# FFN hidden-activation transposes for the middle chunks moved from TensorE through PSUM to VectorE 32×32 block transposes through SBUF, with the semaphore that announces them

A Trainium2 kernel in raw Bass, reviewed for correctness before it was run.

## The reference

~~~python
import math
import jax, jax.numpy as jnp
from jax import lax
import numpy as np
D_MODEL = 1024
BATCH = 1
SEQ = 256
DEPTH = 2
CONV_WIDTH = D_MODEL // 2
CONV_HEAD_DIM = 64
N_CONV_HEADS = CONV_WIDTH // CONV_HEAD_DIM
CONV_K = 3
SSM_WIDTH = D_MODEL - CONV_WIDTH
SSM_GROUP = 16
SSM_GROUPS = SSM_WIDTH // SSM_GROUP
SSM_STATE = 64
MIX_WIDTH = CONV_WIDTH + SSM_WIDTH
IN_COLS = 3 * CONV_WIDTH + SSM_WIDTH
D_FF = ((8 * D_MODEL // 3 + 127) // 128) * 128
PLE_DIM = 256
EPS = 1e-6
DT_MIN = 1e-3
DT_MAX = 1e-1
kernel_name = "hymba_style_conv_s5_macaron_trunk"
def rmsnorm(x, g):
    xf = x.astype(jnp.float32)
    xf = xf * lax.rsqrt(jnp.mean(xf * xf, axis=-1, keepdims=True) + EPS)
    return (xf * g.astype(jnp.float32)).astype(x.dtype)
def swiglu(u, w_gate, w_up, w_down):
    return (jax.nn.silu(u @ w_gate) * (u @ w_up)) @ w_down
def short_conv_group(z_b, z_c, z_v, conv_w, conv_b):
    v = z_c * z_v
    rhs = conv_w.astype(v.dtype)[:, None, :]
    y = lax.conv_general_dilated(
        v, rhs, window_strides=(1,), padding=[(CONV_K - 1, 0)],
        dimension_numbers=("NWC", "WIO", "NWC"), feature_group_count=CONV_WIDTH)
    return z_b * (y + conv_b.astype(v.dtype))
def s5_group(u_s, A_re, A_im, B_re, B_im, C_re, C_im, D, log_dt, glu_w, glu_b):
    f32 = jnp.float32
    bsz, L, _ = u_s.shape
    u = u_s.astype(f32).reshape(bsz, L, SSM_GROUPS, SSM_GROUP)
    ar, ai = A_re.astype(f32), A_im.astype(f32)
    dt = jnp.exp(log_dt.astype(f32))[:, None]
    mag = jnp.exp(ar * dt)
    ph = ai * dt
    lb_re, lb_im = mag * jnp.cos(ph), mag * jnp.sin(ph)
    nr, ni = lb_re - 1.0, lb_im
    den = ar * ar + ai * ai
    f_re = (nr * ar + ni * ai) / den
    f_im = (ni * ar - nr * ai) / den
    br, bi = B_re.astype(f32), B_im.astype(f32)
    bb_re = f_re[..., None] * br - f_im[..., None] * bi
    bb_im = f_re[..., None] * bi + f_im[..., None] * br
    bu_re = jnp.einsum("blgh,gph->blgp", u, bb_re)
    bu_im = jnp.einsum("blgh,gph->blgp", u, bb_im)
    a_re = jnp.broadcast_to(lb_re[None, None], (1, L, SSM_GROUPS, SSM_STATE))
    a_im = jnp.broadcast_to(lb_im[None, None], (1, L, SSM_GROUPS, SSM_STATE))
    def combine(e1, e2):
        a1r, a1i, b1r, b1i = e1
        a2r, a2i, b2r, b2i = e2
        return (a1r * a2r - a1i * a2i,
                a1r * a2i + a1i * a2r,
                a2r * b1r - a2i * b1i + b2r,
                a2r * b1i + a2i * b1r + b2i)
    _, _, h_re, h_im = lax.associative_scan(combine, (a_re, a_im, bu_re, bu_im), axis=1)
    y = (jnp.einsum("blgp,ghp->blgh", h_re, C_re.astype(f32))
         - jnp.einsum("blgp,ghp->blgh", h_im, C_im.astype(f32))
         + D.astype(f32) * u)
    y = y.reshape(bsz, L, SSM_WIDTH)
    zg = jax.nn.gelu(y)
    out = zg * jax.nn.sigmoid(zg @ glu_w.astype(f32) + glu_b.astype(f32))
    return out.astype(u_s.dtype)
def setup_inputs(seed: int = 0) -> dict:
    key = jax.random.key(seed)
    ks = iter(jax.random.split(key, 40))
    nrm = lambda shape, s: jax.random.normal(next(ks), shape, jnp.float32) * s
    gain = lambda shape: 1.0 + nrm(shape, 0.02)
    n = jnp.arange(SSM_STATE, dtype=jnp.float32)
    log_dt = jax.random.uniform(next(ks), (DEPTH, SSM_GROUPS), jnp.float32,
                                math.log(DT_MIN), math.log(DT_MAX))
    return {
        "x": nrm((BATCH, SEQ, D_MODEL), 1.0),
        "p": nrm((DEPTH, BATCH, SEQ, PLE_DIM), 1.0),
        "ffn1_norm": gain((DEPTH, D_MODEL)),
        "ffn1_w_gate": nrm((DEPTH, D_MODEL, D_FF), D_MODEL ** -0.5),
        "ffn1_w_up": nrm((DEPTH, D_MODEL, D_FF), D_MODEL ** -0.5),
        "ffn1_w_down": nrm((DEPTH, D_FF, D_MODEL), D_FF ** -0.5),
        "mix_norm": gain((DEPTH, D_MODEL)),
        "w_in": nrm((DEPTH, D_MODEL, IN_COLS), D_MODEL ** -0.5),
        "conv_w": nrm((DEPTH, CONV_K, CONV_WIDTH), CONV_K ** -0.5),
        "conv_b": nrm((DEPTH, CONV_WIDTH), 0.02),
        "ssm_A_re": -0.5 + nrm((DEPTH, SSM_GROUPS, SSM_STATE), 0.01),
        "ssm_A_im": math.pi * n + nrm((DEPTH, SSM_GROUPS, SSM_STATE), 0.01),
        "ssm_B_re": nrm((DEPTH, SSM_GROUPS, SSM_STATE, SSM_GROUP), (2 * SSM_GROUP) ** -0.5),
        "ssm_B_im": nrm((DEPTH, SSM_GROUPS, SSM_STATE, SSM_GROUP), (2 * SSM_GROUP) ** -0.5),
        "ssm_C_re": nrm((DEPTH, SSM_GROUPS, SSM_GROUP, SSM_STATE), (2 * SSM_STATE) ** -0.5),
        "ssm_C_im": nrm((DEPTH, SSM_GROUPS, SSM_GROUP, SSM_STATE), (2 * SSM_STATE) ** -0.5),
        "ssm_D": nrm((DEPTH, SSM_GROUPS, SSM_GROUP), 1.0),
        "ssm_log_dt": log_dt,
        "glu_w": nrm((DEPTH, SSM_WIDTH, SSM_WIDTH), SSM_WIDTH ** -0.5),
        "glu_b": nrm((DEPTH, SSM_WIDTH), 0.02),
        "conv_out_norm": gain((DEPTH, CONV_WIDTH)),
        "ssm_out_norm": gain((DEPTH, SSM_WIDTH)),
        "w_out": nrm((DEPTH, MIX_WIDTH, D_MODEL), MIX_WIDTH ** -0.5),
        "ffn2_norm": gain((DEPTH, D_MODEL)),
        "ffn2_w_gate": nrm((DEPTH, D_MODEL, D_FF), D_MODEL ** -0.5),
        "ffn2_w_up": nrm((DEPTH, D_MODEL, D_FF), D_MODEL ** -0.5),
        "ffn2_w_down": nrm((DEPTH, D_FF, D_MODEL), D_FF ** -0.5),
        "ple_norm": gain((DEPTH, D_MODEL)),
        "ple_w_gate": nrm((DEPTH, D_MODEL, D_MODEL), D_MODEL ** -0.5),
        "ple_w_proj": nrm((DEPTH, PLE_DIM, D_MODEL), PLE_DIM ** -0.5),
        "final_norm": gain((D_MODEL,)),
    }
def reference(x, p, ffn1_norm, ffn1_w_gate, ffn1_w_up, ffn1_w_down, mix_norm, w_in,
              conv_w, conv_b, ssm_A_re, ssm_A_im, ssm_B_re, ssm_B_im, ssm_C_re, ssm_C_im,
              ssm_D, ssm_log_dt, glu_w, glu_b, conv_out_norm, ssm_out_norm, w_out,
              ffn2_norm, ffn2_w_gate, ffn2_w_up, ffn2_w_down, ple_norm, ple_w_gate,
              ple_w_proj, final_norm):
    h = x
    for i in range(DEPTH):
        h = h + 0.5 * swiglu(rmsnorm(h, ffn1_norm[i]), ffn1_w_gate[i], ffn1_w_up[i], ffn1_w_down[i])
        z = rmsnorm(h, mix_norm[i]) @ w_in[i]
        z_b = z[..., :CONV_WIDTH]
        z_c = z[..., CONV_WIDTH:2 * CONV_WIDTH]
        z_v = z[..., 2 * CONV_WIDTH:3 * CONV_WIDTH]
        z_s = z[..., 3 * CONV_WIDTH:]
        y_a = short_conv_group(z_b, z_c, z_v, conv_w[i], conv_b[i])
        y_s = s5_group(z_s, ssm_A_re[i], ssm_A_im[i], ssm_B_re[i], ssm_B_im[i],
                       ssm_C_re[i], ssm_C_im[i], ssm_D[i], ssm_log_dt[i], glu_w[i], glu_b[i])
        y = jnp.concatenate([rmsnorm(y_a, conv_out_norm[i]), rmsnorm(y_s, ssm_out_norm[i])], axis=-1)
        h = h + y @ w_out[i]
        h = h + 0.5 * swiglu(rmsnorm(h, ffn2_norm[i]), ffn2_w_gate[i], ffn2_w_up[i], ffn2_w_down[i])
        gate = jax.nn.sigmoid(rmsnorm(h, ple_norm[i]) @ ple_w_gate[i])
        h = h + (p[i] @ ple_w_proj[i]) * gate
    return rmsnorm(h, final_norm)
_drawn_inputs = setup_inputs
def setup_inputs(seed=0):
    import zlib
    import numpy as np
    out = dict(_drawn_inputs(seed))
    spreads = {}
    factors = {'ffn1_norm': 4.585,
     'conv_b': 4.423,
     'ssm_A_re': 200.0,
     'glu_b': 8.0,
     'conv_out_norm': 19.386,
     'ssm_out_norm': 18.548,
     'ffn2_norm': 7.444,
     'ple_norm': 200.0,
     'final_norm': 21.328,
     'ssm_A_im': 29.952,
     'ssm_B_re': 40.648,
     'ssm_B_im': 41.416,
     'ssm_C_re': 40.936,
     'ssm_C_im': 41.152,
     'ssm_log_dt': 33.232}
    for name, (base, spread) in spreads.items():
        noise = np.random.default_rng([zlib.crc32(name.encode()), seed]).standard_normal(out[name].shape)
        drawn = base * np.exp(spread * noise) if base else spread * noise
        out[name] = __import__('jax').numpy.asarray(drawn.astype(out[name].dtype))
    for name, factor in factors.items():
        out[name] = (out[name] * factor).astype(out[name].dtype)
    return out
~~~

## The kernel before

This version passed the check below.

Parts that the change does not touch are left out, as marked.

~~~python
import math
from contextlib import ExitStack
import concourse.bass as bass
from concourse import mybir
F32 = mybir.dt.float32
F32R = mybir.dt.float32r
I32 = mybir.dt.int32
ALU = mybir.AluOpType
ACT = mybir.ActivationFunctionType
P = 128
D = 1024
SEQ = 256
DEPTH = 2
NT = SEQ // P
KD = D // P
CW = D // 2
NCH = CW // P
FF = 2816
FC = 256
NFC = FF // FC
PLE = 256
EPS = 1e-6
UNIT = 2048
SLOTS = 3
T = 4
NCK = SEQ // T
NB = 16
GRP = 16
ST = 64
U_FFN1 = 0
U_IN = U_FFN1 + 3 * NFC
U_GLU = U_IN + 8
U_WOUT_A0 = U_GLU + 1
U_WOUT_A1 = U_WOUT_A0 + 1
U_WOUT_S = U_WOUT_A1 + 1
U_FFN2 = U_WOUT_S + 2
U_PROJ = U_FFN2 + 3 * NFC
U_GATE = U_PROJ + 1
UNITS = U_GATE + 4
assert UNITS % SLOTS == 0 and UNITS == 84
IN_COLS = [1536, 1792, 512, 1024, 768, 1280, 0, 256]
V_NORM = [0, 8, 16, 24]
V_CW, V_CB, V_GB, V_GA, V_GS = 32, 44, 48, 52, 56
V_AR, V_AI, V_LDT, V_D = 60, 76, 96, 112
LOG2E = 1.4426950408889634
LN2_HI, LN2_LO = 0.693359375, -2.12194440e-4
ROUND = 12582912.0
# ... lines 48 to 50 left out
GELU_C = math.sqrt(2 / math.pi)
UA = 8
DVE_LINKS = 6
NPV = 13
NBC = 5
NB_B = 2
ACC = (2, 3, 4, 5)
SIDE_BANKS = (0, 1, 6, 7)
GLU_BANKS = (6, 7, 0, 1)
E_BANKS = (6, 7, 2, 3)
EA = (0, 2)
STAT = (256, 0)
TURNED = (2, 3, 7)
def trunk(nc, x, p, ffn1_norm, ffn1_w_gate, ffn1_w_up, ffn1_w_down, mix_norm, w_in, conv_w, conv_b,
          ssm_A_re, ssm_A_im, ssm_B_re, ssm_B_im, ssm_C_re, ssm_C_im, ssm_D, ssm_log_dt, glu_w, glu_b,
          conv_out_norm, ssm_out_norm, w_out, ffn2_norm, ffn2_w_gate, ffn2_w_up, ffn2_w_down,
          ple_norm, ple_w_gate, ple_w_proj, final_norm, out):
    with ExitStack() as ctx:
        def sb(name, shape, dt=F32):
            return ctx.enter_context(nc.sbuf_tensor(name, shape, dt))
        def sem(name):
            return ctx.enter_context(nc.semaphore(name))
        raw = sb("raw", [P, SLOTS, UNIT])
        wH = sb("wH", [P, SLOTS, UNIT], F32R)
        wL = sb("wL", [P, SLOTS, UNIT], F32R)
        xres = sb("xres", [P, NT, D])
        uH = sb("uH", [P, KD, SEQ], F32R)
        uL = sb("uL", [P, KD, SEQ], F32R)
        tg = sb("tg", [P, 2, 512])
        hTH = sb("hTH", [P, 2, SEQ], F32R)
        hTL = sb("hTL", [P, 2, SEQ], F32R)
        pTH = sb("pTH", [P, 2, SEQ], F32R)
        pTL = sb("pTL", [P, 2, SEQ], F32R)
        pvec = sb("pvec", [P, P])
        pvT = sb("pvT", [P, DEPTH, P])
        ldt = sb("ldt", [P, 2])
        hgb = sb("hgb", [P, NCH])
        pnat = sb("pnat", [P, NT, PLE])
        ident = sb("ident", [P, P])
        ones = sb("ones", [P, P])
        ssq = sb("ssq", [P, NT])
        ssqf = sb("ssqf", [P, 4])
        ms = sb("ms", [P, NT])
        rs = sb("rs", [P, NT])
        ms_y = sb("ms_y", [P, 2, NT])
        rs_y = sb("rs_y", [P, 2, NT])
        mhalf = sb("mhalf", [P, NB])
        mone = sb("mone", [P, NB])
        prm = sb("prm", [P, 28, NB])
        prmi = sb("prmi", [P, NB], I32)
        bufB = sb("bufB", [P, 1024])
        sil = bufB[:, 0:512].rearrange("p (t c) -> p t c", t=NT)
        hid = bufB[:, 512:1024].rearrange("p (t c) -> p t c", t=NT)
        u4 = bufB[:, :].rearrange("p (b c) -> p b c", b=NB)
        bufA = sb("bufA", [P, 2048])
        pp = bufA[:, :].rearrange("p (t n) -> p t n", t=NT)
        us = bufA[:, 0:1024].rearrange("p (i n) -> p i n", i=NCH)
        usq = us.rearrange("p i (c s) -> p i c s", s=T)
        diag = bufA[:, 1024:1280].rearrange("p (t n) -> p t n", t=NT)
        rsb2 = tg[:, 0, 0:SEQ]
        sqy = bufA[:, 0:1024].rearrange("p (i n) -> p i n", i=NCH)
        t1 = bufA[:, 0:1024]
        cy = bufA[:, 1024:2048].rearrange("p (i n) -> p i n", i=NCH)
        vv = sb("vv", [P, NCH, SEQ + 2])
        ctmp = sb("ctmp", [P, SEQ])
        pvec0 = ctmp[:, 0:P]
        rsb = ctmp
        Gr = sb("Gr", [P, NB, T + 1, 32])
        Gi = sb("Gi", [P, NB, T + 1, 32])
        taps = sb("taps", [P, NB, P])
        kc = sb("kc", [P, NB, 32])
        dtmp = pnat[:].rearrange("p t d -> p (t d)").rearrange("p (b c) -> p b c", b=NB)
# ... lines 123 to 146 left out
        ps = ctx.enter_context(nc.psum_tensor("ps", [P, 8, 512], F32))
        kcf = kc[:].rearrange("p b c -> p (b c)")
        u4q = bufB[:, :].rearrange("p (i q c) -> p i q c", i=NCH, q=4)
        yq = ps[:, 6:8, :].rearrange("p h (k q c) -> p h q k c", k=T, q=4)
        zgq = zgT.rearrange("p (h e) (c k) -> p h k e c", h=2, k=T)
        thv = th.rearrange("p (i n) -> p i n", i=NCH)
        ld = [sem(f"ld{s}") for s in range(SLOTS)]
        first_ld, second_ld, b_ld = sem("first_ld"), sem("second_ld"), sem("b_ld")
        wh_done, wl_half, wl_done, wt_used = sem("wh_done"), sem("wl_half"), sem("wl_done"), sem("wt_used")
        x_ld = [sem(f"x_ld{t}") for t in range(NT)]
        vec0_ld, vec_ld, bc_ld, fin_ld, stored = (sem(n) for n in ("vec0_ld", "vec_ld", "bc_ld", "fin_ld", "stored"))
        consts = sem("consts")
        pv_full, pvt_ps, pvt_done = sem("pv_full"), sem("pvt_ps"), sem("pvt_done")
        pvt0_ps, pvt0_done = sem("pvt0_ps"), sem("pvt0_done")
        x_ready = sem("x_ready")
        xt_ps, tg_done, uh_done, ul_done = sem("xt_ps"), sem("tg_done"), sem("uh_done"), sem("ul_done")
        ssq_done, rs_done = sem("ssq_done"), sem("rs_done")
        gu_t0, sil_done, hid_done, down_t0 = sem("gu_t0"), sem("sil_done"), sem("hid_done"), sem("down_t0")
        ht_ps, hh_done, hl_done, acc_t0 = sem("ht_ps"), sem("hh_done"), sem("hl_done"), sem("acc_t0")
        ct_ps, ct_done, pt_ps, pth_done = sem("ct_ps"), sem("ct_done"), sem("pt_ps"), sem("pth_done")
        ptl_done, hgb_done = sem("ptl_done"), sem("hgb_done")
        ssm_ready, et_ps, et_done = sem("ssm_ready"), sem("et_ps"), sem("et_done")
        etd_done = sem("etd_done")
        kt_ps, kt_done = sem("kt_ps"), sem("kt_done")
        kc_ps, kc_done, kc_full, taps_done = sem("kc_ps"), sem("kc_done"), sem("kc_full"), sem("taps_done")
        rsx_done, ems_done, z_out, u4a_done, u4d_done = (
            sem("rsx_done"), sem("ems_done"), sem("z_out"), sem("u4a_done"), sem("u4d_done"))
        diag_done, rsb_ps, rsb_done, us_done = sem("diag_done"), sem("rsb_ps"), sem("rsb_done"), sem("us_done")
        c_out, cv_done = sem("c_out"), sem("cv_done")
        dl_ps, rot_in, scan_done, rot_out, s_done, y_ps = (
            sem("dl_ps"), sem("rot_in"), sem("scan_done"), sem("rot_out"), sem("s_done"), sem("y_ps"))
        convd_done, sq_done, sqs_done, st_ps, msy_done, rsy_done = (
            sem("convd_done"), sem("sq_done"), sem("sqs_done"), sem("st_ps"), sem("msy_done"),
            sem("rsy_done"))
        yh_done, yl_done, xa_done = sem("yh_done"), sem("yl_done"), sem("xa_done")
        ysq_done, cub_done, tanh_done, zg_done = sem("ysq_done"), sem("cub_done"), sem("tanh_done"), sem("zg_done")
        zt_ps, ze_done, zgh_done, zgl_done, s0_done = (
# ... lines 184 to 188 left out
        PER_SLOT = UNITS // SLOTS
        FFN_BASE = (U_FFN1, U_FFN2)
        def rs_at(l, m):
            return l * 3 + (1, None, 2, 3)[m]
        def norm_turn(l, m, q):
            return (0, 2, 1, 3)[q] if l + m == 0 else q
        def used(l, n):
            return l * UNITS + n + 1 + SLOTS
# ... lines 197 to 202 left out
        def _(sp):
# ... lines 204 to 210 left out
            def unit(l, n, slot, halves):
                sp.wait_ge(wl_done, l * UNITS + n + 1)
                sp.sem_inc(passed, 1)
                for dst, src in halves:
                    sp.dma_start(dst, src).then_inc(ld[slot], 16)
            def rows(slot, w2d, row):
                v = w2d[bass.ds(row, 2 * P), :].rearrange("(k p) n -> p k n", p=P)
# ... lines 218 to 222 left out
            def ffn(l, base, wg, wu, wd, then=None, later=None, middle=None, after=None):
# ... lines 224 to 230 left out
                for part in range(2):
                    slot = (base + part) % SLOTS
                    halves = gate_up(slot, wg, wu, 0, part)
                    if l == 0 and base + part < 2:
                        if part == 1:
                            sp.dma_start(xres[:, 1, :], x[0, P:2 * P, :]).then_inc(x_ld[1], 16)
                            for dst, src in halves:
                                sp.dma_start(dst[:, 0:2], src[:, 0:2]).then_inc(second_ld, 16)
                        halves = [(dst[:, 2:4], src[:, 2:4]) for dst, src in halves]
                    unit(l, base + part, slot, halves)
# ... lines 241 to 319 left out
        def _(act):
            nc.scalar.preload_act_table_set("silu_and_others")
            def split(l, n, slot, load, between=None):
# ... lines 323 to 328 left out
                for a in range(2):
# ... lines 330 to 333 left out
                    w = slice(a * UNIT // 2, (a + 1) * UNIT // 2)
                    nc.scalar.activation(wH[:, slot, w], raw[:, slot, w], ACT.Copy).then_inc(wh_done, 1)
            def split_at(l, n, between=None):
                split(l, n, n % SLOTS, n // SLOTS + 1, between)
# ... lines 338 to 352 left out
            def norm_H(l, m, q):
                t, h, turn = q // 2, q % 2, norm_turn(l, m, q)
                act.wait_ge(tg_done, l * 16 + (4 * m + turn + 1))
                nc.scalar.activation(uH[:, 4 * h:4 * h + 4, t * P:(t + 1) * P],
                                     tg[:, turn % 2, :].rearrange("p (k n) -> p k n", k=4),
                                     ACT.Copy).then_inc(uh_done, 1)
            def norm(l, m, first, second):
                split_at(l, first)
# ... lines 361 to 367 left out
            def mixer_norm(l):
# ... lines 369 to 372 left out
                act.wait_ge(kt_ps, l + 1)
                nc.scalar.activation(kcf, ps[:, 0, :], ACT.Copy).then_inc(kt_done, 1)
                norm_H(l, 1, 2)
                norm_H(l, 1, 3)
                squares(l, 1, 1)
                E_turned(l, 0, 0)
                act.wait_ge(kc_ps, l + 1)
                nc.scalar.activation(kcf, ps[:, 1, :], ACT.Copy).then_inc(kc_done, 1)
                E_turned(l, 0, 2)
                split_at(l, U_IN + 2)
                for t in range(NT):
                    act.wait_ge(rsx_done, l * 2 + (t + 1))
                    nc.scalar.activation(diag[:, t, :], ident[:], ACT.Copy, scale=rs[:, t:t + 1]).then_inc(diag_done, 1)
                act.wait_ge(rsb_ps, l + 1)
                nc.scalar.activation(rsb[:], ps[:, 4, 0:SEQ], ACT.Copy).then_inc(rsb_done, 1)
                act.wait_ge(ul_done, l * 16 + 8)
                nc.scalar.activation(rsb2, ps[:, 4, 0:SEQ], ACT.Square).then_inc(rsb_done, 1)
                E_turned(l, 1, 0)
                E_turned(l, 1, 2)
            def E_turned(l, r, b):
                if r == 0 and b == 0:
                    act.wait_ge(ssm_ready, l * 2 + 2)
                act.wait_ge(et_ps, l * 8 + (4 * r + b + 1))
                nc.scalar.activation((ETr, ETi)[r][:, 4 * b:4 * b + 4, :],
                                     ps[:, E_BANKS[b], :].rearrange("p (b c) -> p b c", b=4),
                                     ACT.Copy).then_inc(et_done, 1)
            def silus(l, f, i, unit_b, between=None):
                for t in range(NT):
                    if t == 1 and between:
                        between()
                    if t == 0:
                        act.wait_ge(gu_t0, l * (2 * NFC) + i + (f * NFC + 1))
                    else:
                        act.wait_ge(wt_used, used(l, unit_b))
                    nc.scalar.activation(sil[:, t, :], ps[:, t, 0:FC], ACT.Silu,
                                         scale=rs[:, t:t + 1]).then_inc(sil_done, 1)
            def hidden_H(l, f, i):
                act.wait_ge(ht_ps, l * (2 * NFC) + i + (f * NFC + 1))
                nc.scalar.activation(hTH[:], ps[:, 6, :].rearrange("p (k n) -> p k n", k=2),
                                     ACT.Copy).then_inc(hh_done, 1)
            def last_hidden_H(l, f):
                act.wait_ge(ht_ps, l * (2 * NFC) + (f + 1) * NFC)
                for t in range(NT):
                    if t == 0:
                        act.wait_ge(down_t0, l * 2 + (f + 1))
                    else:
                        act.wait_ge(wt_used, used(l, FFN_BASE[f] + 3 * NFC - 2))
                        act.wait_ge(hl_done, l * (2 * NFC + 2) + (f + 1) * (NFC + 1) - 1)
                    nc.scalar.activation(hTH[:, :, t * P:(t + 1) * P],
                                         ps[:, 6, :].rearrange("p (k n) -> p k n", k=2)[:, :, t * P:(t + 1) * P],
                                         ACT.Copy).then_inc(hh_done, 1)
            def vectors_turned(l, first):
                act.wait_ge(pvt_ps, l + 1)
                nc.scalar.activation(pvT[:, l, first:P], ps[:, 7, first:P], ACT.Copy).then_inc(pvt_done, 1)
            def c_turned(l, r):
                act.wait_ge(ct_ps, l * 2 + (r + 1))
                for g in range(2):
                    src = ps[64 * g:64 * g + 64, TURNED[r], :].rearrange("p (b g h) -> p b g h", b=NB, g=2)
                    nc.scalar.activation((cr, nci)[r][64 * g:64 * g + 64], src[:, :, g, :], ACT.Copy,
                                         scale=(1.0, -1.0)[r]).then_inc(ct_done, 1)
            def p_turned(l):
                act.wait_ge(pt_ps, l + 1)
                nc.scalar.activation(pTH[:], ps[:, TURNED[2], :].rearrange("p (k n) -> p k n", k=2),
                                     ACT.Copy).then_inc(pth_done, 1)
            def ffn(l, f):
                base = FFN_BASE[f]
# ... lines 439 to 443 left out
                if l + f == 0:
                    silus(0, 0, 0, 1, lambda: split_at(0, 2))
                    split_at(0, 3)
                else:
                    silus(l, f, 0, base + 1, between)
                if f == 1 and l + 1 < DEPTH:
                    vectors_turned(l + 1, 0)
                def step(i):
                    hidden_H(l, f, i - 1)
                    for part in range(3):
# ... lines 454 to 465 left out
            def split_y(l, k, gain):
# ... lines 467 to 476 left out
                if k == 1:
                    act.wait_ge(msy_done, l * 2 + 1)
                nc.scalar.activation(sqy, src, ACT.Square).then_inc(sq_done, 1)
            def mixer(l):
                def drive_in(h):
                    act.wait_ge(us_done, l * 2 + (h + 1))
                    for n in range(UA):
                        s, q = n % 4, n // 4
                        nc.scalar.activation(u4q[32 * s:32 * s + 32, 2 * h:2 * h + 2, q, :], usq[32 * q:32 * q + 32, 2 * h:2 * h + 2, :, s],
                                             ACT.Copy).then_inc(u4a_done, 1)
                def place_taps(k):
                    for s in range(T - k):
                        nc.scalar.activation(taps[32 * s:32 * s + 32, :, 32 * (s + k):32 * (s + k) + 32],
                                             kc[32 * (3 - k):32 * (3 - k) + 32], ACT.Copy).then_inc(taps_done, 1)
                def conv_first(i):
                    act.wait_ge(z_out, l * 4 + (i // 2 + 1))
# ... lines 493 to 502 left out
                def gelu_evac(h):
                    act.wait_ge(zt_ps, l * 2 + (h + 1))
                    nc.scalar.activation(zgq[:, h], ps[:, 2 + h, :].rearrange("p (k e c) -> p k e c", k=T, e=2),
                                         ACT.Copy, scale=0.5).then_inc(ze_done, 1)
                def gelu_H(h):
                    act.wait_ge(ze_done, l * 2 + (h + 1))
                    if h == 1:
                        act.wait_ge(wt_used, used(l, U_IN + 7))
                    dst = hTH[:] if h == 0 else uH[:, NCH + 2:NCH + 4, :]
                    nc.scalar.activation(dst, zgT[:, 2 * h:2 * h + 2, :], ACT.Copy).then_inc(zgh_done, 1)
                drive_in(0)
                split_at(l, U_IN + 3)
# ... lines 515 to 521 left out
                act.wait_ge(pvt_done, l + 1)
                nc.scalar.activation(hgb[:], pvT[:, l, V_GB:V_GB + NCH], ACT.Copy, scale=0.5).then_inc(hgb_done, 1)
                split_at(l, U_IN + 5)
                conv_first(0)
# ... lines 526 to 554 left out
            def embedding(l):
                for q in range(4):
                    act.wait_ge(wt_used, used(l, U_PROJ))
                    nc.scalar.activation(pp[:, q // 2, (q % 2) * 512:(q % 2) * 512 + 512],
                                         ps[:, SIDE_BANKS[q], :], ACT.Copy, scale=0.5).then_inc(pp_done, 1)
                split_at(l, U_GATE + 2)
                split_at(l, U_GATE + 3)
                act.wait_ge(rs_done, rs_at(l, 3))
                def gate(q):
                    if q == 0:
                        act.wait_ge(acc_t0, l * 5 + 5)
                    if q == 2 and l + 1 == DEPTH:
                        act.wait_ge(last_half, 1)
# ... lines 568 to 596 left out
            def first_norm():
                act.wait_ge(pvt0_ps, 1)
                nc.scalar.activation(pvT[:, 0, 0:KD], ps[:, 7, 0:KD], ACT.Copy).then_inc(pvt0_done, 1)
                norm_H(0, 0, 0)
                split_at(0, 0)
# ... lines 602 to 607 left out
            def finish(t):
                act.wait_ge(rs_done, 3 * DEPTH + (t + 1))
                act.wait_ge(fin_x, 2 * t + 1)
                nc.scalar.activation(pp[:, t, 0:512], pp[:, t, 0:512], ACT.Copy, scale=rs[:, t:t + 1]).then_inc(fin_act, 1)
                act.wait_ge(fin_act, t + 1)
                act.dma_start(out[0, t * P:(t + 1) * P, 0:512], pp[:, t, 0:512]).then_inc(stored, 16)
# ... lines 614 to 623 left out
        def _(dve):
# ... lines 625 to 631 left out
            def half_split(l, n, slot, a):
                w = slice(a * UNIT // 2, (a + 1) * UNIT // 2)
                dve.wait_ge(wh_done, l * (2 * UNITS) + n * 2 + (a + 1))
                nc.vector.tensor_tensor(wL[:, slot, w], raw[:, slot, w], wH[:, slot, w].bitcast(F32),
                                        ALU.subtract).then_inc((wl_half, wl_done)[a], 1)
            def split(l, n, slot):
                half_split(l, n, slot, 0)
# ... lines 639 to 650 left out
            def rest(l, m, q):
# ... lines 652 to 654 left out
                nc.vector.tensor_tensor(uL[at], tg[:, turn % 2, :].rearrange("p (k n) -> p k n", k=4),
                                        uH[at].bitcast(F32), ALU.subtract).then_inc(ul_done, 1)
            def half_norm(l, m, t):
                for step in (gained, rest):
# ... lines 659 to 666 left out
            def into_norm(l, m, banks, scale, acc, unit, first, second):
                residual(l, 0, banks, scale, acc_t0, l * 5 + acc, x_ready)
                half_norm(l, m, 0)
                residual(l, 1, banks, scale, wt_used, used(l, unit), x_ready)
# ... lines 671 to 673 left out
            def into_mixer(l):
                residual(l, 0, ACC, 0.5, acc_t0, l * 5 + 1, x_ready)
                dve.wait_ge(pvt_done, l + 1)
                half_norm(l, 1, 0)
# ... lines 678 to 680 left out
                E_turned(l, 0, 1)
                E_turned(l, 0, 3)
                split_at(l, U_IN + 2)
            def E_turned(l, r, b):
                if r == 0 and b == 1:
                    dve.wait_ge(ssm_ready, l * 2 + 2)
                dve.wait_ge(et_ps, l * 8 + (4 * r + b + 1))
                nc.vector.tensor_copy((ETr, ETi)[r][:, 4 * b:4 * b + 4, :],
                                      ps[:, E_BANKS[b], :].rearrange("p (b c) -> p b c", b=4)).then_inc(etd_done, 1)
            def hidden(l, f, i, between=None):
                for t in range(NT):
                    if t == 1 and between:
                        between()
                    dve.wait_ge(sil_done, l * (4 * NFC) + i * 2 + (f * 2 * NFC + t + 1))
                    nc.vector.scalar_tensor_tensor(hid[:, t, :], ps[:, t, FC:2 * FC], rs[:, t:t + 1], sil[:, t, :],
                                                   ALU.mult, ALU.mult).then_inc(hid_done, 1)
            def hidden_L(l, f, i):
                dve.wait_ge(hh_done, l * (2 * NFC + 2) + i + (f * (NFC + 1) + 1))
                nc.vector.tensor_tensor(hTL[:], ps[:, 6, :].rearrange("p (k n) -> p k n", k=2),
                                        hTH[:].bitcast(F32), ALU.subtract).then_inc(hl_done, 1)
            def ffn(l, f):
                base = FFN_BASE[f]
                def between():
                    if f == 0:
                        split_at(l, base + 2)
                    split_at(l, base + 3)
                if l + f == 0:
                    hidden(0, 0, 0, lambda: split_at(0, 2))
                    split_at(0, 3)
                else:
                    hidden(l, f, 0, between)
                def params_L():
                    dve.wait_ge(pth_done, l + 1)
                    nc.vector.tensor_tensor(pTL[:], ps[:, TURNED[2], :].rearrange("p (k n) -> p k n", k=2),
                                            pTH[:].bitcast(F32), ALU.subtract).then_inc(ptl_done, 1)
                def step(i):
                    hidden_L(l, f, i - 1)
                    for part in range(3):
                        if part == 2:
                            hidden(l, f, i)
                        u = base + 1 + part
                        split(l, i * 3 + u, u % SLOTS)
                        if part == 0 and f == 0 and isinstance(i, int):
                            params_L()
                step(1)
                with dve.Fori(2, NFC) as i:
                    step(i)
                for t in range(NT):
                    dve.wait_ge(hh_done, l * (2 * NFC + 2) + (f * (NFC + 1) + NFC + t))
                    nc.vector.tensor_tensor(hTL[:, :, t * P:(t + 1) * P],
                                            ps[:, 6, :].rearrange("p (k n) -> p k n", k=2)[:, :, t * P:(t + 1) * P],
                                            hTH[:, :, t * P:(t + 1) * P].bitcast(F32), ALU.subtract).then_inc(hl_done, 1)
            def two(ap):
                return ap.unsqueeze(1).to_broadcast([P, 2, SEQ])
            def scaled_u(l, h):
                dve.wait_ge(wt_used, used(l, U_IN + h))
                dve.wait_ge(rsb_done, l * 2 + 1)
                nc.vector.tensor_tensor(us[:, 2 * h:2 * h + 2, :], ps[:, h, :].rearrange("p (i n) -> p i n", i=2),
                                        two(rsb[:]), ALU.mult).then_inc(us_done, 1)
            def c_evac(l, h):
                dve.wait_ge(wt_used, used(l, U_IN + 2 + 2 * h))
                dve.wait_ge(rsb_done, l * 2 + 2)
                nc.vector.tensor_tensor(cy[:, 2 * h:2 * h + 2, :], ps[:, 0, :].rearrange("p (i n) -> p i n", i=2),
                                        two(rsb2), ALU.mult).then_inc(c_out, 1)
            def drive_in(l, h):
                dve.wait_ge(us_done, l * 2 + (h + 1))
# ... lines 747 to 750 left out
            def v_evac(l, h):
                dve.wait_ge(wt_used, used(l, U_IN + 3 + 2 * h))
                dve.wait_ge(c_out, l * 2 + (h + 1))
                i = slice(2 * h, 2 * h + 2)
                nc.vector.tensor_tensor(vv[:, i, 2:SEQ + 2], ps[:, 1, :].rearrange("p (i n) -> p i n", i=2), cy[:, i, :],
                                        ALU.mult).then_inc(z_out, 1)
            def b_evac(l, h):
# ... lines 758 to 765 left out
            def rotate_in(l, h):
# ... lines 767 to 775 left out
                dve.wait_ge(rot_in, l * 12 + (6 * h + 4))
                nc.vector.tensor_tensor(zi, zi, zb, ALU.subtract).then_inc(rot_in, 1)
            def scan(l, h):
                _, _, de = tables(h)
# ... lines 780 to 783 left out
            def rotate_out(l, h):
# ... lines 785 to 791 left out
                dve.wait_ge(rot_out, l * 8 + (4 * h + 2))
                nc.vector.tensor_tensor(sr, sr, va, ALU.subtract).then_inc(s_done, 1)
                dve.wait_ge(rot_out, l * 8 + (4 * h + 4))
                nc.vector.tensor_tensor(si_, si_, vb, ALU.add).then_inc(s_done, 1)
            def rest_y(l, k, gain):
                src = (cy, zgT)[k]
                for i in range(NCH):
                    dve.wait_ge(yh_done, l * 8 + (4 * k + i + 1))
                    nc.vector.scalar_tensor_tensor(uL[:, y_at(k, i), :], src[:, i, :], pvT[:, l, gain + i:gain + i + 1],
                                                   uH[:, y_at(k, i), :].bitcast(F32), ALU.mult, ALU.subtract).then_inc(yl_done, 1)
            def mean_y(l, k):
                dve.wait_ge(st_ps, l * 2 + (k + 1))
# ... lines 804 to 809 left out
            def conv(l, i):
# ... lines 811 to 813 left out
                link(l, nc.vector.scalar_tensor_tensor(o, vv[:, i, 1:SEQ + 1], cw(1), o, ALU.mult, ALU.add))
                nc.vector.scalar_tensor_tensor(o, vv[:, i, 0:SEQ], cw(0), o, ALU.mult, ALU.add).then_inc(convd_done, 1)
            def mixer(l):
                def cubic(h):
# ... lines 818 to 826 left out
                def gelu_L(h):
# ... lines 828 to 830 left out
                    nc.vector.tensor_tensor(low, zgT[:, 2 * h:2 * h + 2, :], high.bitcast(F32),
                                            ALU.subtract).then_inc(zgl_done, 1)
                scaled_u(l, 0)
                E_turned(l, 1, 1)
# ... lines 835 to 965 left out
        def _(pool):
# ... lines 967 to 1023 left out
            def setup_E(l):
                pool.wait_ge(pvt_done, l + 1)
                def exp_parts(src):
                    ts(v(X), src, -87.0, 88.0, ALU.max, ALU.min)
                    ts(v(N_), v(X), LOG2E, ROUND)
# ... lines 1029 to 1182 left out
        def _(pe):
# ... lines 1184 to 1249 left out
            def rows_tile(slot, sH, sL, k0, banks, t, first, end, beside=()):
                for k in range(2):
                    at = (slice(None), k0 + k, slice(t * P, (t + 1) * P))
                    for h in range(2):
                        w = slice(D * k + 512 * h, D * k + 512 * h + 512)
                        last = mm3(ps[:, banks[2 * t + h], :], sH[at], sL[at], wH[:, slot, w], wL[:, slot, w],
                                   first and k == 0, end and k == 1)
                        for work in beside:
                            if 4 * t + 2 * k + h in work:
                                work[4 * t + 2 * k + h]()
                return last
            def rows2(l, n, sH, sL, k0, banks, first, end, slot=None, say_t0=None, beside=(), between=None):
                slot = n % SLOTS if slot is None else slot
                take(l, n)
                last = rows_tile(slot, sH, sL, k0, banks, 0, first, end, beside)
# ... lines 1265 to 1268 left out
                rows_tile(slot, sH, sL, k0, banks, 1, first, end, beside).then_inc(wt_used, 1)
            def turn_tile0(l, m):
                q0 = 4 if m == 2 else 5
                return {q0: lambda: turn_x(l, m, 0), q0 + 1: lambda: turn_x(l, m, 1)}
            def down(l, f, i, n, slot, first=False, **more):
                pe.wait_ge(hl_done, l * (2 * NFC + 2) + i + (f * (NFC + 1) + 1))
                rows2(l, n, hTH, hTL, 0, ACC, first, False, slot=slot, **more)
            def last_down(l, f):
                done = l * (2 * NFC + 2) + (f + 1) * (NFC + 1)
                pe.wait_ge(hl_done, done - 1)
                rows2(l, FFN_BASE[f] + 3 * NFC - 1, hTH, hTL, 0, ACC, False, True, say_t0=acc_t0,
                      beside=[turn_tile0(l, (1, 3)[f])], between=lambda: pe.wait_ge(hl_done, done))
            def turn_hidden(l, f, i):
                pe.wait_ge(hid_done, l * (4 * NFC) + i * 2 + (f * 2 * NFC + 2))
                for k in range(2):
                    for t in range(NT):
                        last = nc.tensor.transpose(ps[:, 6, k * SEQ + t * P:k * SEQ + (t + 1) * P],
                                                   hid[:, t, k * P:(k + 1) * P], ident[:])
                last.then_inc(ht_ps, 1)
            def step(l, f, i):
                base = FFN_BASE[f]
                for part in range(2):
                    gate_up(l, i * 3 + (base - 1 + part), (base - 1 + part) % SLOTS, part)
                down(l, f, i - 1, i * 3 + (base + 1), (base + 1) % SLOTS)
                turn_hidden(l, f, i)
            def tap_round(l, r):
                for n, (gains, tables) in enumerate(((Gr, Er), (Gi, Ei))):
                    for j in range(4):
                        b = 4 * r + j
                        last = mul(ps[32 * j:32 * j + 32, 0, P * r:P * r + P], gains[:, b, 0, :],
                                   tables[:, b, :, :].rearrange("p s c -> p (s c)"), start=n == 0, stop=n == 1)
                if r == 3:
                    last.then_inc(kt_ps, 1)
            def turn_taps(l):
                pe.wait_ge(kt_done, l + 1)
                for r in range(4):
                    last = nc.tensor.transpose(ps[:, 1, P * r:P * r + P], kcf[:, P * r:P * r + P], ident[:])
                last.then_inc(kc_ps, 1)
            def turn_params(l, which):
                if which < 2:
                    if which == 0:
                        pe.wait_ge(pvt_done, l + 1)
                        pe.wait_ge(bc_ld, (l + 1) * (16 * NBC))
# ... lines 1312 to 1315 left out
                    last.then_inc(ct_ps, 1)
                else:
                    for k in range(2):
                        for t in range(NT):
                            last = nc.tensor.transpose(ps[:, TURNED[which], k * SEQ + t * P:k * SEQ + (t + 1) * P],
                                                       pnat[:, t, k * P:(k + 1) * P], ident[:])
                    last.then_inc(pt_ps, 1)
            def ffn(l, f):
                base = FFN_BASE[f]
                if l + f == 0:
                    very_first_gate_up()
                else:
                    first_gate_up(l, f)
                take(l, base + 2)
                for t in range(NT):
                    pe.wait_ge(hid_done, l * (4 * NFC) + (f * 2 * NFC + t + 1))
                    gate_up_tile((base + 2) % SLOTS, 0, t)
                    if f == 1 and t == 1 and l + 1 < DEPTH:
                        turn_vectors(l + 1)
                turn_hidden(l, f, 0)
                take(l, base + 3)
                gate_up_tile((base + 3) % SLOTS, 1, 0)
                if f == 0:
                    for which in range(3):
                        turn_params(l, which)
                gate_up_tile((base + 3) % SLOTS, 1, 1)
                if f == 0:
                    pe.wait_ge(ct_done, l * 4 + 4)
                down(l, f, 0, base + 4, (base + 4) % SLOTS, first=True)
                turn_hidden(l, f, 1)
                with pe.Fori(2, NFC - 1) as i:
                    step(l, f, i)
                i = NFC - 1
                for part in range(2):
                    n = base + 3 * i - 1 + part
                    gate_up(l, n, n % SLOTS, part)
                n = base + 3 * i + 1
                down(l, f, i - 1, n, n % SLOTS, say_t0=down_t0, between=lambda: turn_hidden(l, f, i))
                last_down(l, f)
            def w_in_unit(l, j, between=None):
                n = U_IN + j
                take(l, n)
                if j in (2, 3):
                    pe.wait_ge(us_done, l * 2 + (j - 1))
                elif j in (4, 6):
                    pe.wait_ge(c_out, l * 2 + (j // 2 - 1))
                elif j in (5, 7):
                    pe.wait_ge(z_out, l * 4 + (j // 2 - 1))
# ... lines 1364 to 1369 left out
                for i in range(2):
                    if i == 1 and between:
                        between()
                    for k in range(KD):
                        c = slice(i * P, (i + 1) * P)
                        last = mm3(ps[:, j % 2, i * SEQ:(i + 1) * SEQ], w[:, k, c], r[:, k, c], uH[:, k, :], uL[:, k, :],
                                   k == 0, k == KD - 1)
                last.then_inc(wt_used, 1)
# ... lines 1378 to 1486 left out
            def embedding(l):
# ... lines 1488 to 1491 left out
                pe.wait_ge(ul_done, l * 16 + 14)
                rows2(l, U_GATE, uH, uL, 0, ACC, True, False, between=lambda: pe.wait_ge(ul_done, l * 16 + 16))
                rows2(l, U_GATE + 1, uH, uL, 2, ACC, False, False)
                pe.wait_ge(pp_done, l * 4 + 4)
                turned = {5: lambda: (turn_x(l + 1, 0, 0), turn_x(l + 1, 0, 1))} if l + 1 < DEPTH else {}
                if l + 1 == DEPTH:
                    for j in (2, 3):
                        take(l, U_GATE + j)
                        last = rows_tile((U_GATE + j) % SLOTS, uH, uL, 2 * j, ACC, 0, False, j == 3)
                    last.then_inc(acc_t0, 1)
                    for h in range(2):
                        for j in (2, 3):
# ... lines 1504 to 1512 left out
                for t in range(NT):
                    for j in (2, 3):
# ... lines 1515 to 1520 left out
                        elif j == 3:
                            last.then_inc(acc_t0, 1)
            def warm(count):
                for _ in range(count):
# ... lines 1525 to 1536 left out
_INS = ["x", "p", "ffn1_norm", "ffn1_w_gate", "ffn1_w_up", "ffn1_w_down", "mix_norm", "w_in", "conv_w", "conv_b",
# ... lines 1538 to 1540 left out
def kernel(**inputs):
# ... lines 1542 to 1547 left out
    for name in _INS:
        a = _np.ascontiguousarray(inputs[name])
        arrays[f"in_{name}_dram"] = a
        args.append(nc.dram_tensor(f"in_{name}_dram", a.shape, _mybir.dt.from_np(a.dtype), kind="ExternalInput").ap())
    args.append(nc.dram_tensor("out_0_dram", (1, SEQ, D), F32, kind="ExternalOutput").ap())
# ... lines 1553 to 1556 left out
~~~

## The change

The feed-forward loop turned each 256-column hidden chunk with four TensorE transposes into PSUM bank 6. For chunks 1 to 9 the change has VectorE do this with sixteen 32×32 block transposes from `hid` into a new SBUF tile `hTf`, so TensorE can go from one down-projection straight to the next gate/up product. Chunks 0 and 10 keep the TensorE path and bank 6. One semaphore, `ht_turned`, counts turned chunks whichever engine turned them, so the ScalarE and VectorE consumers keep their wait counts.

~~~diff
--- before.py
+++ after.py
@@ -78,8 +78,9 @@
         uL = sb("uL", [P, KD, SEQ], F32R)
         tg = sb("tg", [P, 2, 512])
         hTH = sb("hTH", [P, 2, SEQ], F32R)
         hTL = sb("hTL", [P, 2, SEQ], F32R)
+        hTf = sb("hTf", [P, 2, SEQ])
         pTH = sb("pTH", [P, 2, SEQ], F32R)
         pTL = sb("pTL", [P, 2, SEQ], F32R)
         pvec = sb("pvec", [P, P])
         pvT = sb("pvT", [P, DEPTH, P])
@@ -100,8 +101,11 @@
         prmi = sb("prmi", [P, NB], I32)
         bufB = sb("bufB", [P, 1024])
         sil = bufB[:, 0:512].rearrange("p (t c) -> p t c", t=NT)
         hid = bufB[:, 512:1024].rearrange("p (t c) -> p t c", t=NT)
+        hidb = bufB[:, 512:1024].rearrange("p (t k c) -> p t k c", t=NT, k=2)
+        hTb = hTf[:].rearrange("p k (t n) -> p t k n", t=NT)
+        hidden_ps = lambda: ps[:, 6, :].rearrange("p (k n) -> p k n", k=2)
         u4 = bufB[:, :].rearrange("p (b c) -> p b c", b=NB)
         bufA = sb("bufA", [P, 2048])
         pp = bufA[:, :].rearrange("p (t n) -> p t n", t=NT)
         us = bufA[:, 0:1024].rearrange("p (i n) -> p i n", i=NCH)
@@ -161,9 +165,9 @@
         x_ready = sem("x_ready")
         xt_ps, tg_done, uh_done, ul_done = sem("xt_ps"), sem("tg_done"), sem("uh_done"), sem("ul_done")
         ssq_done, rs_done = sem("ssq_done"), sem("rs_done")
         gu_t0, sil_done, hid_done, down_t0 = sem("gu_t0"), sem("sil_done"), sem("hid_done"), sem("down_t0")
-        ht_ps, hh_done, hl_done, acc_t0 = sem("ht_ps"), sem("hh_done"), sem("hl_done"), sem("acc_t0")
+        ht_turned, hh_done, hl_done, acc_t0 = sem("ht_turned"), sem("hh_done"), sem("hl_done"), sem("acc_t0")
         ct_ps, ct_done, pt_ps, pth_done = sem("ct_ps"), sem("ct_done"), sem("pt_ps"), sem("pth_done")
         ptl_done, hgb_done = sem("ptl_done"), sem("hgb_done")
         ssm_ready, et_ps, et_done = sem("ssm_ready"), sem("et_ps"), sem("et_done")
         etd_done = sem("etd_done")
@@ -406,13 +410,13 @@
                         act.wait_ge(wt_used, used(l, unit_b))
                     nc.scalar.activation(sil[:, t, :], ps[:, t, 0:FC], ACT.Silu,
                                          scale=rs[:, t:t + 1]).then_inc(sil_done, 1)
             def hidden_H(l, f, i):
-                act.wait_ge(ht_ps, l * (2 * NFC) + i + (f * NFC + 1))
-                nc.scalar.activation(hTH[:], ps[:, 6, :].rearrange("p (k n) -> p k n", k=2),
-                                     ACT.Copy).then_inc(hh_done, 1)
+                act.wait_ge(ht_turned, l * (2 * NFC) + i + (f * NFC + 1))
+                src = hidden_ps() if isinstance(i, int) and i == 0 else hTf[:]
+                nc.scalar.activation(hTH[:], src, ACT.Copy).then_inc(hh_done, 1)
             def last_hidden_H(l, f):
-                act.wait_ge(ht_ps, l * (2 * NFC) + (f + 1) * NFC)
+                act.wait_ge(ht_turned, l * (2 * NFC) + (f + 1) * NFC)
                 for t in range(NT):
                     if t == 0:
                         act.wait_ge(down_t0, l * 2 + (f + 1))
                     else:
@@ -695,10 +699,17 @@
                     nc.vector.scalar_tensor_tensor(hid[:, t, :], ps[:, t, FC:2 * FC], rs[:, t:t + 1], sil[:, t, :],
                                                    ALU.mult, ALU.mult).then_inc(hid_done, 1)
             def hidden_L(l, f, i):
                 dve.wait_ge(hh_done, l * (2 * NFC + 2) + i + (f * (NFC + 1) + 1))
-                nc.vector.tensor_tensor(hTL[:], ps[:, 6, :].rearrange("p (k n) -> p k n", k=2),
-                                        hTH[:].bitcast(F32), ALU.subtract).then_inc(hl_done, 1)
+                src = hidden_ps() if isinstance(i, int) and i == 0 else hTf[:]
+                nc.vector.tensor_tensor(hTL[:], src, hTH[:].bitcast(F32), ALU.subtract).then_inc(hl_done, 1)
+            def turn_blocks(l, f, i):
+                dve.wait_ge(hid_done, l * (4 * NFC) + i * 2 + (f * 2 * NFC + 2))
+                for a in range(4):
+                    for b in range(4):
+                        last = nc.vector.transpose(hTb[32 * b:32 * b + 32, :, :, 32 * a:32 * a + 32],
+                                                   hidb[32 * a:32 * a + 32, :, :, 32 * b:32 * b + 32])
+                last.then_inc(ht_turned, 1)
             def ffn(l, f):
                 base = FFN_BASE[f]
                 def between():
                     if f == 0:
@@ -712,20 +723,23 @@
                 def params_L():
                     dve.wait_ge(pth_done, l + 1)
                     nc.vector.tensor_tensor(pTL[:], ps[:, TURNED[2], :].rearrange("p (k n) -> p k n", k=2),
                                             pTH[:].bitcast(F32), ALU.subtract).then_inc(ptl_done, 1)
-                def step(i):
+                def step(i, turned=True, params=False):
                     hidden_L(l, f, i - 1)
                     for part in range(3):
                         if part == 2:
                             hidden(l, f, i)
+                            if turned:
+                                turn_blocks(l, f, i)
                         u = base + 1 + part
                         split(l, i * 3 + u, u % SLOTS)
-                        if part == 0 and f == 0 and isinstance(i, int):
+                        if part == 0 and params:
                             params_L()
-                step(1)
-                with dve.Fori(2, NFC) as i:
+                step(1, params=f == 0)
+                with dve.Fori(2, NFC - 1) as i:
                     step(i)
+                step(NFC - 1, turned=False)
                 for t in range(NT):
                     dve.wait_ge(hh_done, l * (2 * NFC + 2) + (f * (NFC + 1) + NFC + t))
                     nc.vector.tensor_tensor(hTL[:, :, t * P:(t + 1) * P],
                                             ps[:, 6, :].rearrange("p (k n) -> p k n", k=2)[:, :, t * P:(t + 1) * P],
@@ -1283,15 +1297,14 @@
                 for k in range(2):
                     for t in range(NT):
                         last = nc.tensor.transpose(ps[:, 6, k * SEQ + t * P:k * SEQ + (t + 1) * P],
                                                    hid[:, t, k * P:(k + 1) * P], ident[:])
-                last.then_inc(ht_ps, 1)
+                last.then_inc(ht_turned, 1)
             def step(l, f, i):
                 base = FFN_BASE[f]
                 for part in range(2):
                     gate_up(l, i * 3 + (base - 1 + part), (base - 1 + part) % SLOTS, part)
                 down(l, f, i - 1, i * 3 + (base + 1), (base + 1) % SLOTS)
-                turn_hidden(l, f, i)
             def tap_round(l, r):
                 for n, (gains, tables) in enumerate(((Gr, Er), (Gi, Ei))):
                     for j in range(4):
                         b = 4 * r + j
@@ -1341,9 +1354,8 @@
                 gate_up_tile((base + 3) % SLOTS, 1, 1)
                 if f == 0:
                     pe.wait_ge(ct_done, l * 4 + 4)
                 down(l, f, 0, base + 4, (base + 4) % SLOTS, first=True)
-                turn_hidden(l, f, 1)
                 with pe.Fori(2, NFC - 1) as i:
                     step(l, f, i)
                 i = NFC - 1
                 for part in range(2):
~~~

## The check

The check is the build for the chip, then a run in the instruction-level simulator with its race detector on. The run must end, and the outputs must be finite and agree with the reference within bounds. The ways it can end:

A. it passes
B. a data race: two accesses to the same memory (SBUF, PSUM or DRAM) that nothing orders, a PSUM bank conflict among them
C. a semaphore race: a wait that different increments can meet, or an increment or clear that is not ordered with a wait and can change what the wait sees
D. deadlock or hang: instructions wait on each other for ever, whether the build finds the cycle, the simulator stops, or the run times out
E. NaN or inf turns up in an output or on the way
F. wrong values: finite, but they differ from the reference by more than the check allows
G. a read of memory that was never written or still holds another tile's data, or an access out of bounds
H. the build refuses the kernel: no space, an operand or instruction that the hardware rules do not allow, or a check of the builder such as low-precision accumulation
I. the chip stops the program with an error

## The review, before the run

NFC is 11. TensorE takes units, relative to `base`, in this order: gate/up(i) is 3i-1 and 3i, then down(i-1) is 3i+1.

**hTH and hTL reuse (least trusted).** `hidden_H(i)` overwrites the single `hTH`, which down(i-1) reads.
- Before, its wait on `ht_ps` was met by `turn_hidden(l, f, i)`, which TensorE issued after `down(l, f, i - 1, ...)`. That one increment therefore also said that down(i-1) was finished.
- Now `last.then_inc(ht_turned, 1)` in `turn_blocks` comes from VectorE. Its chain is `hid_done` ← `sil_done` ← `gu_t0` and `wt_used` of unit 3i. All of these precede down(i-1), unit 3i+1, in TensorE's order.
- ScalarE's last weight split before `hidden_H(i)` is unit 3i+3. It reuses the slot of unit 3i, so by the slot arithmetic it needs only unit 3i consumed.
- No shown wait therefore covers unit 3i+1. With i=1, ScalarE may write chunk 1 into `hTH` while `down(l, f, 0, base + 4, ...)` still reads chunk 0.
- `hidden_L(1)` has the same exposure on `hTL`, because it waits only on `hh_done`.
- The timing is close. Down is 24 matmuls of 512 columns, at least about 5 µs. Silu, the hidden product and sixteen small transposes take about 4 µs.

**PSUM banks 0 and 1.** `turn_hidden(l, f, i)` also carried `pe.wait_ge(hid_done, ...)`, which kept gate/up(i+1) from overwriting banks 0 and 1 before VectorE's `hidden(i)` had read `ps[:, t, FC:2 * FC]`.
- That call is gone from `step` and from the chunk 1 prologue.
- Of the gate/up tiles, only the prologue's for chunk 1 have their own explicit `hid_done` wait.
- The body of `gate_up` is left out, but it receives a unit and a slot, not a chunk count. `take` on unit 3i+2 is met by a VectorE split that precedes `hidden(i)` in VectorE's order.
- Gate/up(2) thus appears unordered with VectorE's read of chunk 1. The Trainium skill's PSUM page makes a TensorE write against a VectorE read of one bank and quadrant a collision.

**hTf.** `turn_blocks(i+1)` follows `hidden_L(i)` on VectorE, and that waited for `hh_done(i)`, so ScalarE's read is finished too. The sixteen transposes signal once, on the last; VectorE is a strict FIFO, so this should hold.

**hid and sil.** `turn_blocks` waits for `hid_done` at i·2+2, so its same-engine read after write is fenced. `hidden(i+1)` comes after `hh_done(i)`, which follows the transposes. `sil` is rewritten only after `ht_turned`, which follows `hidden`.

**ht_turned counts.** There is one increment per chunk: TensorE for 0, VectorE for 1 to 9, TensorE for 10. VectorE's first follows `hh_done(0)`. TensorE's last follows `hid_done(10)`. The two producers are ordered, so no wait can be met by the wrong increment.

**Source selection.** The literal 0 reads bank 6; loop values and literal 9 read `hTf`. VectorE's `Fori(2, NFC - 1)` plus `step(NFC - 1, turned=False)` covers 2 to 10. `params=f == 0` keeps `params_L` once per layer.

**Layout.** `hTf[32b+c, k, 128t+32a+r]` receives `hid[32a+r, t, 128k+32b+c]`, the layout of the TensorE transpose. The Trainium skill's VectorE page limits its transpose to independent 32×32 blocks, which the loop over a and b respects.

**Bank 6.** It is rewritten for chunk 10 after down(9) has waited on `hl_done(9)`. Safe.

**Build and space.** `hTf` adds 2 KiB per partition. The transpose takes three free dimensions in fp32; its builder rules are not visible, a small risk.

**Deadlock and numerics.** Every new wait points to earlier work. The transpose only moves data.

The lost ordering on `hTH`/`hTL`, and probably on banks 0 and 1, stays open.

A 7%, B 80%, C 3%, D 1%, E 1%, F 2%, G 1%, H 5%, I 0%.

Forecast: B

## The result

The version failed with a data race.

~~~text
PsumBankConflict: PSUM bank conflict (core 0): PE WRITE(ps) and the earlier Activation READ(ps) both use PSUM bank 0, partitions 0-31, and nothing orders them: the earlier instruction is Activation instruction #29 and engine PE is only synchronized with Activation instructions through #28. Two engines may not access one 2048-byte PSUM bank within the same 32-partition quadrant at the same time, reads included and whether or not their bytes overlap (here partitions 0-127 on Activation and 0-127 on PE): the bank is one single-ported RAM per partition and the hardware does not arbitrate. On trn2 the NEFF runs to completion and NRT reports TRAINIUM_NC_ERROR_TYPE_PSUM_COLLISION (NRT_EXEC_COMPLETED_WITH_ERR, code 1004), a colliding read can return corrupted data and a colliding Activation or DVE write is mostly dropped; measured for every pairing of a PE write, an Activation read or write and a DVE read or write in one block, clean across quadrants and across banks. Order the two with a semaphore wait, or put them on different banks. (neuron-cc's scheduler fences such pairs, in a pass concourse does not run; Tile serializes the accesses to each PSUM bank.)
Prior Instruction I-621 : ACT Activation wait:S[gu_t0]>=2 out=[dt.float32@bufB_set:[[1024, 128], [1, 256]]] in=[dt.float32@ps_set:[[4096, 128], [1, 256]], 0, dt.float32@rs_set:[[2, 128], [1, 1]], 0] func=ActivationFunctionType.Silu  update:S[sil_done]++1
Current Instruction I-4105 :  PE Matmult wait:S[wl_done]>=R[PE_tmp_4102] out=[dt.float32@ps_set:[[4096, 128], [1, 512]]] in=[dt.float32r@wH_set+4096:[[6144, 128], [1, 512]], dt.float32r@uH_set:[[2048, 128], [1, 128]]] start_tensor_calc=True stop_tensor_calc=False tile_size=(128, 128) tile_position=(0, 0) 
~~~

## The repair

A later version passed the same check. Against the failing version:

~~~diff
--- before.py
+++ after.py
@@ -406,19 +406,22 @@
                         between()
                     if t == 0:
                         act.wait_ge(gu_t0, l * (2 * NFC) + i + (f * NFC + 1))
                     else:
                         act.wait_ge(wt_used, used(l, unit_b))
                     nc.scalar.activation(sil[:, t, :], ps[:, t, 0:FC], ACT.Silu,
                                          scale=rs[:, t:t + 1]).then_inc(sil_done, 1)
             def hidden_H(l, f, i):
                 act.wait_ge(ht_turned, l * (2 * NFC) + i + (f * NFC + 1))
-                src = hidden_ps() if isinstance(i, int) and i == 0 else hTf[:]
+                src = hidden_ps()
+                if not (isinstance(i, int) and i == 0):
+                    act.wait_ge(wt_used, used(l, i * 3 + (FFN_BASE[f] + 1)))
+                    src = hTf[:]
                 nc.scalar.activation(hTH[:], src, ACT.Copy).then_inc(hh_done, 1)
             def last_hidden_H(l, f):
                 act.wait_ge(ht_turned, l * (2 * NFC) + (f + 1) * NFC)
                 for t in range(NT):
                     if t == 0:
                         act.wait_ge(down_t0, l * 2 + (f + 1))
                     else:
                         act.wait_ge(wt_used, used(l, FFN_BASE[f] + 3 * NFC - 2))
                         act.wait_ge(hl_done, l * (2 * NFC + 2) + (f + 1) * (NFC + 1) - 1)
@@ -1293,20 +1296,23 @@
                 rows2(l, FFN_BASE[f] + 3 * NFC - 1, hTH, hTL, 0, ACC, False, True, say_t0=acc_t0,
                       beside=[turn_tile0(l, (1, 3)[f])], between=lambda: pe.wait_ge(hl_done, done))
             def turn_hidden(l, f, i):
                 pe.wait_ge(hid_done, l * (4 * NFC) + i * 2 + (f * 2 * NFC + 2))
                 for k in range(2):
                     for t in range(NT):
                         last = nc.tensor.transpose(ps[:, 6, k * SEQ + t * P:k * SEQ + (t + 1) * P],
                                                    hid[:, t, k * P:(k + 1) * P], ident[:])
                 last.then_inc(ht_turned, 1)
+            def hidden_read(l, f, i):
+                pe.wait_ge(hid_done, l * (4 * NFC) + i * 2 + (f * 2 * NFC + 2))
             def step(l, f, i):
                 base = FFN_BASE[f]
+                hidden_read(l, f, i - 1)
                 for part in range(2):
                     gate_up(l, i * 3 + (base - 1 + part), (base - 1 + part) % SLOTS, part)
                 down(l, f, i - 1, i * 3 + (base + 1), (base + 1) % SLOTS)
             def tap_round(l, r):
                 for n, (gains, tables) in enumerate(((Gr, Er), (Gi, Ei))):
                     for j in range(4):
                         b = 4 * r + j
                         last = mul(ps[32 * j:32 * j + 32, 0, P * r:P * r + P], gains[:, b, 0, :],
                                    tables[:, b, :, :].rearrange("p s c -> p (s c)"), start=n == 0, stop=n == 1)
@@ -1352,18 +1358,19 @@
                     for which in range(3):
                         turn_params(l, which)
                 gate_up_tile((base + 3) % SLOTS, 1, 1)
                 if f == 0:
                     pe.wait_ge(ct_done, l * 4 + 4)
                 down(l, f, 0, base + 4, (base + 4) % SLOTS, first=True)
                 with pe.Fori(2, NFC - 1) as i:
                     step(l, f, i)
                 i = NFC - 1
+                hidden_read(l, f, i - 1)
                 for part in range(2):
                     n = base + 3 * i - 1 + part
                     gate_up(l, n, n % SLOTS, part)
                 n = base + 3 * i + 1
                 down(l, f, i - 1, n, n % SLOTS, say_t0=down_t0, between=lambda: turn_hidden(l, f, i))
                 last_down(l, f)
             def w_in_unit(l, j, between=None):
                 n = U_IN + j
                 take(l, n)
~~~

## Which parts matter

Each of these was run through the same check:

- only the part of the repair at lines 415 to 415 (from `src = hidden_ps() if isinstance(i, int) and i == 0 else hTf[:]`) of the failing version: failed with a data race, as before
- only the part of the repair at lines 1302 to 1304 (from `def step(l, f, i):`) of the failing version: failed with a data race ("RaceCondition: Single-core race (core 0) / WRITE(hTH) without proper synchronization with prior op READ(hTH) which is PE instruction #146, but this WRITE is only synchronized with PE instructions through #141. / Prior Instruction I-4075 :  PE Matmult out=[dt.float32@ps_set+1536:[[4096, 128], [1, 512]]] in=[dt.float32r@wL_set+2560:[[6144, 128], [1, 512]], dt.float32r@hTH_set:[[512, 128], [1, 128]]] start_tensor_calc=False stop_tensor_calc=False tile_size=(128, 128) tile_position=(0, 0) ")
- the repair without its part at lines 415 to 415 (from `src = hidden_ps() if isinstance(i, int) and i == 0 else hTf[:]`) of the failing version: failed with a data race ("RaceCondition: Single-core race (core 0) / WRITE(hTH) without proper synchronization with prior op READ(hTH) which is PE instruction #146, but this WRITE is only synchronized with PE instructions through #141. / Prior Instruction I-4075 :  PE Matmult out=[dt.float32@ps_set+1536:[[4096, 128], [1, 512]]] in=[dt.float32r@wL_set+2560:[[6144, 128], [1, 512]], dt.float32r@hTH_set:[[512, 128], [1, 128]]] start_tensor_calc=False stop_tensor_calc=False tile_size=(128, 128) tile_position=(0, 0) ")
- the repair without its part at lines 1361 to 1361 (from `for part in range(2):`) of the failing version: failed with a data race, as before

## Why

**What was lost.** Before the change, `turn_hidden(l, f, i)` ordered two things besides transposing.
- Its wait, `pe.wait_ge(hid_done, ...)`, held TensorE until the chunk's gate and up banks had been read.
- Its increment came after `down(l, f, i - 1, ...)` in TensorE's order, so it told ScalarE that the readers of `hTH` were done.

The change deletes that call from `step` and from the prologue for chunk 1. It moves the increment to VectorE's `turn_blocks`. No line replaces either order.

**The reported conflict.** The prior instruction is a Silu waiting for `S[gu_t0]>=2`. In `silus` the count is `l * (2 * NFC) + i + (f * NFC + 1)`, so this is chunk 1 of the first FFN, tile 0, reading bank 0.

The current instruction is a matmul with `start_tensor_calc=True`, a register-valued `wl_done` wait and weights at `wH_set+4096`, which is slot 2. With base 0, trip 2 of the loop calls `gate_up` for unit 2·3 − 1 = 5 in slot (−1) % 3 = 2. It is therefore the first matmul of chunk 2.

The wait on `wl_done` cannot order the pair. VectorE's `step(1)` splits units 4 and 5, then runs `hidden(l, f, 1)`, then splits unit 6. The split of unit 5 needs ScalarE's high part of that unit, not the Silu. The tool says the same: TensorE is synchronized through Activation #28, and the Silu is #29. ScalarE's own loop lines are left out, so what #28 is has to be inferred.

Before the change, `turn_hidden(l, f, 1)` waited for `hid_done` at 1·2 + 2 = 4. That needs both `hidden` products, and each of those waits for its Silu. In the failing version TensorE has waited only for the 2 of chunk 0.

**The second fault.** With only the repair at lines 1302 to 1304 in place, the run stops on `WRITE(hTH)` against a TensorE read. That read uses `wL_set+2560`, which is slot 1 (2048) plus column 512, and writes `ps_set+1536`, bank 3, which is `ACC[1]`. Its number, I-4075, lies before the loop's I-4105. It fits `down(l, f, 0, base + 4, ...)`, unit 4. `hidden_H(l, f, 1)` overwrites `hTH` once VectorE has turned chunk 1, whether or not unit 4 is finished.

**What the repair does.**
- `hidden_read(l, f, i - 1)` in `step` restores the `hid_done` wait ahead of the loop's gate/up. It removes the printed conflict.
- The same call before the last gate/up, outside the loop, covers chunk 9. Without it the run fails with a data race as before; the exact pair is not printed.
- `act.wait_ge(wt_used, used(l, i * 3 + (FFN_BASE[f] + 1)))` makes `hidden_H` wait for down(i−1). For chunk 1 this is unit 4. It also protects `hTL`, since `hidden_L` waits on `hh_done`. Without it, the run fails on `hTH`.

Each part alone that was run failed, and dropping either of two parts failed. The `step` part was not dropped by itself, but the call after the loop comes too late to order the printed pair. All three places are therefore needed, and they restore real ordering, so this is a cure. The rewritten choice of `src` selects the same source as before and plays no part.

**Not settled.** How often the accesses would truly overlap in time is not shown. An `hTL` race was never reported by itself.

## On a chip

Yes, if the accesses meet. The Trainium skill's PSUM page measures a TensorE write against a ScalarE read in one bank and quadrant as a collision: the run ends with error 1004 and the reader mostly gets wrong data. By the code alone, an early write to `hTH` would also give wrong down-projection sums; no run shows how likely either overlap is on silicon.

## The review in hindsight

The forecast was right. The deciding step was to ask what the removed `turn_hidden` had ordered besides moving data, and to find both answers: the finished readers of `hTH`, and the `hid_done` wait before gate/up reuses banks 0 and 1. The reasoning that "`take` on unit 3i+2 is met by a VectorE split that precedes `hidden(i)`" is why TensorE was not held back in the printed conflict, with unit 5 for i=1.

Two weaknesses remain. The `hTH` fault that the review put first was real, but of the bank reuse it said only that it "appears unordered"; the run stopped on the banks, and `hTH` was reported only in runs where they were at least partly repaired. It also named only VectorE's read of `ps[:, t, FC:2 * FC]`. The Silu in `silus` reads `ps[:, t, 0:FC]` from the same bank and was released by the same lost wait. Listing every reader of `ps[:, t, ...]` would have found it. The estimate of 5 µs against 4 µs decided nothing, because the checker goes by order, not timing.

## What to carry to other kernels

When an instruction is moved to another engine, list everything that its wait and its increment ordered for the old engine, not only the data it carried. Its wait may have guarded the next reuse of a PSUM bank, and its increment may have stood for the end of earlier work on that engine. Replace each lost order with waits that cover every later reuse, whether it falls in the prologue, the loop or the peeled last trip; here leaving out the wait at the last trip alone still failed. For PSUM, list all readers and writers of the bank on every engine, since accesses to other columns in the same quadrant can collide too.
